# A change to a kernel

A Trainium2 kernel in raw Bass. Each change is traced through the code before it is run; then its result is given, and at the end why.

## The inputs

From the reference program:

~~~python
D_MODEL = 1024
BATCH = 1
SEQ = 512
DEPTH = 1
GRID_W = 64
CTX_LEN = 256
CTX_CHUNK = 64
N_MOD = 6
EPS = 1e-6
HG_HEADS = 8
HG_HEAD_K = 128
HG_HEAD_V = D_MODEL // HG_HEADS
HG_KEY = HG_HEADS * HG_HEAD_K
HG_VAL = HG_HEADS * HG_HEAD_V
GLA_HEADS = 4
GLA_KEY = D_MODEL // 2
GLA_VAL = D_MODEL
GLA_HEAD_K = GLA_KEY // GLA_HEADS
GLA_HEAD_V = GLA_VAL // GLA_HEADS
GLA_GATE_RANK = 16
GLA_GATE_NORMALIZER = 16.0
IN_SIZES = (HG_KEY, HG_KEY, HG_KEY, HG_VAL, HG_VAL,
            GLA_KEY, GLA_KEY, GLA_VAL, GLA_VAL, GLA_GATE_RANK, GLA_GATE_RANK,
            D_MODEL, D_MODEL)
D_IN = 3 * HG_KEY + 2 * HG_VAL + 2 * GLA_KEY + 2 * GLA_VAL + 2 * GLA_GATE_RANK + 2 * D_MODEL
PEER_HEADS = 8
PEER_N_KEYS = 128
PEER_EXPERTS = PEER_N_KEYS * PEER_N_KEYS
PEER_QUERY_DIM = 256
PEER_SUB_DIM = PEER_QUERY_DIM // 2
PEER_TOPK = 16
PEER_BLOCK = 128
DEPTH_2 = 2
N_MIXERS = 2
N_MLA = (DEPTH_2 + 1) // 2
N_SSM = DEPTH_2 // 2
MLA_HEADS = 8
QK_NOPE = 128
QK_ROPE = 64
V_DIM = 128
def setup_inputs(seed=0):
    out = dict(first_inputs(seed))
    for name, value in second_inputs(seed + 1).items():
        if name != "x":
            out[name + "_2"] = value
    return out
def setup_inputs(seed=0):
    import zlib
    import numpy as np
    out = dict(_drawn_inputs(seed))
    spreads = {}
    factors = {'ctx': 3.577,
     'c_ctx': 5.181,
     'ada_b': 3.529,
     'hgrn_norm_g': 4.296,
     'gla_gk_w': 3.053,
     'gla_gk_b': 8.0,
     'gla_norm_g': 5.169,
     'norm_ffn_g': 8.0,
     'peer_wq': 3.45,
     'peer_k1': 3.535,
     'peer_k2': 3.52,
     'peer_u': 3.854,
     'peer_v': 3.451,
     'mla_q_norm_2': 8.0,
     'mla_kv_norm_2': 8.0,
     'ssm_log_dt_2': 61.936,
     'ssm_a_re_2': 64.0,
     'ssm_a_im_2': 56.2,
     'ssm_b_re_2': 64.0,
     'ssm_b_im_2': 64.0,
     'ssm_c_re_2': 64.0,
     'ssm_c_im_2': 64.0,
     'ssm_b_glu_2': 64.0,
     'mlp_b1_2': 8.0,
     'mlp_b2_2': 6.099,
     'mod_mix_b_2': 8.0,
     'mod_ffn_b_2': 5.087,
     'ln_mix_b_2': 3.738,
     'ln_ffn_b_2': 3.894}
    for name, (base, spread) in spreads.items():
        noise = np.random.default_rng([zlib.crc32(name.encode()), seed]).standard_normal(out[name].shape)
        drawn = base * np.exp(spread * noise) if base else spread * noise
        out[name] = jnp.asarray(drawn.astype(out[name].dtype))
    for name, factor in factors.items():
        out[name] = (out[name] * factor).astype(out[name].dtype)
    return out
~~~

## The kernel

This version passes the check below. Parts that the changes do not touch are left out, as marked.

~~~python
import concourse.bass as bass
from concourse import mybir
from contextlib import ExitStack
import math
import numpy as np
F32 = mybir.dt.float32
U32 = mybir.dt.uint32
I32 = mybir.dt.int32
F32R = mybir.dt.float32r
ALU = mybir.AluOpType
ACT = mybir.ActivationFunctionType
AXX = mybir.AxisListType.X
P = 128
T = 512
TC = 256
D = 1024
KT = D // P
# ... lines 18 to 24 left out
PEER_H, NKEY, TOPK = 8, 128, 16
TT = T // P
# ... lines 27 to 44 left out
    def do(self, ins):
        self.n += 1
        ins.then_inc(self.sem, 1)
# ... lines 48 to 51 left out
    def then(self, ins):
        self.do(ins)
        self.sync()
    def loop(self, n, per, body):
        at = self.n
# ... lines 57 to 67 left out
class Phase:
# ... lines 69 to 75 left out
    def sb(self, name, shape, dt=F32):
        return self.ctx.enter_context(self.nc.sbuf_tensor(f"{self.name}_{name}", shape, dt))
    def banks(self, name, n=1):
        return self.ctx.enter_context(self.nc.psum_tensor(f"{self.name}_{name}", [P, n * 512], F32))
    def sems(self, *names):
        out = [self.nc.alloc_semaphore(f"{self.name}_{n}") for n in names]
        SPENT.extend(out)
        return out if len(out) > 1 else out[0]
# ... lines 84 to 95 left out
class Modulation:
    def __init__(self, nc, K, ph, d, first, tiles, R, vecs, ring=None, rows=None, prod=None):
        self.nc, self.K, self.d, self.first, self.tiles, self.vecs = nc, K, d, first, tiles, vecs
        V = len(vecs)
        self.ring = ph.sb("mod_ring", [P, R, D]) if ring is None else ring
        self.rows = ph.sb("c_rows", [P, V, D]) if rows is None else rows
# ... lines 102 to 106 left out
        for n, (row, _) in enumerate(self.vecs):
# ... lines 108 to 111 left out
        V = len(self.vecs)
# ... lines 113 to 120 left out
        V = len(self.vecs)
# ... lines 122 to 126 left out
    def sum(self, act, n):
        for u, (_, at) in enumerate(self.vecs):
            V = len(self.vecs)
            act.wait_ge(*((self.multiplied, n + 1) if u == V - 1 else (self.silu, n + 2)))
            self.nc.scalar.activation(self.prod[:, u, :], self.prod[:, u, :], ACT.Copy,
                                      accum_out=self.K.mod[:, bass.ds(n + at, 1)]).then_inc(self.summed, 1)
    def finish(self, eng, V_):
        V, n = len(self.vecs), self.tiles
        st = Steps(eng, self.v)
        b = VEC["mod_b"][0] + self.first
        eng.wait_ge(self.summed, V * (n + 1))
        for _, at in self.vecs:
# ... lines 139 to 142 left out
def front(nc, K, d):
    MT, BY_ROWS = 16, 6
    order = [n for pair in zip(range(BY_ROWS, 2 * BY_ROWS), range(BY_ROWS)) for n in pair] + list(range(2 * BY_ROWS, MT))
    with Phase(nc, "front") as ph:
# ... lines 147 to 152 left out
        rows = ph.sb("c_rows", [P, 2, D])
# ... lines 154 to 309 left out
NPR = T // PR
def heads_phase(nc, K, d, name, w_dram, heads, vt, gate_norm, y, scan_scale, lora=False):
# ... lines 312 to 318 left out
    with Phase(nc, name) as ph:
# ... lines 320 to 327 left out
        hp, hcp = K.hp, K.hcp
        wp = ph.sb("w_parts", [P, 2, 2, KT * P], F32R)
# ... lines 330 to 348 left out
        if lora:
# ... lines 350 to 352 left out
            flat = state[:].rearrange("p d n v -> p (d n v)")
# ... lines 354 to 360 left out
        if hg:
            po = ph.banks("o_ps")
            o_ps = [po]
        else:
            o_ps = [pkv[:, u * T:(u + 1) * T] for u in range(vt)]
        ready = K.hg_ready if hg else ph.sems(*[f"w_ready{i}" for i in range(R)])
        (w_hi, w_lo, proj_done, stored, sig_done, key_done, ln_done, z_min, z_exp, dif_done, exp_done, prep_done, tr_done, tr_stored,
         s_done, mask_done, kv_done, state_done, q_exp, q_ready, o_done, osq_done, sum_done, sum_read, rstd_done, sg_done, sg_ready,
         y_done, v, a) = ph.sems(
# ... lines 370 to 372 left out
        h_full, h_hi, h_lo, gr_in, gr_hi, gr_lo, gr_done, gr_stored, zeroed = ph.sems(
# ... lines 374 to 404 left out
        def _(pe):
# ... lines 406 to 440 left out
            def kvs(h, dr):
# ... lines 442 to 448 left out
                first = NPR - 1 if dr == 0 else 0
# ... lines 450 to 587 left out
        def _(act):
            A = nc.scalar.activation
            st = Steps(act, a)
            def high(m):
                if m < heads * NW:
                    act.wait_ge(ready[m % R], 16 * (m // R + 1))
                    A(wp[:, m % 2, 0, :], ring[m % R], ACT.Copy).then_inc(w_hi, 1)
# ... lines 595 to 616 left out
            def log_sigmoid(H, dr):
                act.wait_ge(z_min, 2 * H + dr + 1)
                st.then(A(na[:], na[:], ACT.Exp))
                A(na[:], na[:], ACT.Ln, bias=1.0).then_inc(ln_done, 1)
# ... lines 621 to 643 left out
            def squares(h):
                for u in range(vt):
# ... lines 646 to 648 left out
                    A((osq, rstd)[u][:], o_ps[u][:, 0:T], ACT.Square).then_inc(osq_done, 1)
            def root(h):
                act.wait_ge(sum_done, h + 1)
                A(rstd[:], psc[:], ACT.Ln, scale=1.0 / (P * vt), bias=EPS).then_inc(sum_read, 1)
                act.wait_ge(sum_read, h + 1)
                A(rstd[:], rstd[:], ACT.Exp, scale=-0.5).then_inc(rstd_done, 1)
            def gates(h):
# ... lines 656 to 659 left out
            if hg:
                high(0)
                for src, dst in ((K.h, hp), (K.hc, hcp)):
                    for k in range(KT):
                        act.wait_ge(h_full, (0 if dst is hp else KT) + k + 1)
# ... lines 665 to 744 left out
        def _(dve):
# ... lines 746 to 805 left out
            def query_decay(h):
                dve.wait_ge(q_exp, h + 1)
                V.tensor_tensor(q_dec[:], q_dec[:], q_sb[:].unsqueeze(1).to_broadcast([P, 2, T]), ALU.mult).then_inc(q_ready, 1)
# ... lines 809 to 825 left out
            def gates(h):
# ... lines 827 to 837 left out
            if hg:
                def modulated(n):
                    src, gain, shift = ((K.h, K.gs_mix, 0), (K.hc, K.gs_ctx, MOD_TILES))[n // KT]
                    k = n % KT
                    V.tensor_scalar(src[:, k, :], src[:, k, :], gain[:, k:k + 1], K.mod[:, shift + k:shift + k + 1], ALU.mult,
                                    ALU.add).then_inc(h_full, 1)
                def first_low(m):
                    dve.wait_ge(w_hi, m + 1)
                    V.tensor_tensor(wp[:, m, 1, :], ring[m], wp[:, m, 0, :].bitcast(F32), ALU.subtract).then_inc(w_lo, 1)
# ... lines 847 to 906 left out
def mix_out(nc, K, d, yp, merged, merged_lo, merged_hi, ring):
    SIG, BRANCH, WO = (0, 2 * KT), (KT, 3 * KT), 4 * KT
    TILES, BANKS, AHEAD, SPARE = 5 * KT, 6, 3, 28
    with Phase(nc, "mix_out") as ph:
        raw, ready = K.out_slots.raw, K.out_slots.ready
        R = WeightSlots.R
        wp = ph.sb("w_parts", [P, 4, 2, KT * P], F32R)
# ... lines 914 to 921 left out
        (x_in, w_hi, w_lo, used, y_hi, y_lo, sig_done, gated, product_done, m_full, m_hi, m_lo, x_done, sq_done, sq_added, sum_done,
         a) = ph.sems(
# ... lines 924 to 960 left out
        def _(g):
            G = nc.gpsimd
            g.dma_start(M.rows[:, 0, :], d["c_rows"][0].partition_broadcast(P)).then_inc(M.rows_in, 16)
# ... lines 964 to 1016 left out
        def _(act):
            A = nc.scalar.activation
            st = Steps(act, a)
            def high(n):
# ... lines 1021 to 1025 left out
                A(wp[:, n % 4, 0, :], raw[:, n % R, :], ACT.Copy).then_inc(w_hi, 1)
# ... lines 1027 to 1077 left out
        def _(dve):
            V = nc.vector
            def low(n):
# ... lines 1081 to 1083 left out
                V.tensor_tensor(wp[:, n % 4, 1, :], raw[:, n % R, :], wp[:, n % 4, 0, :].bitcast(F32), ALU.subtract).then_inc(w_lo, 1)
# ... lines 1085 to 1143 left out
def parts_product(nc, out, w, x, ks, start, stop, wait=None):
    for k in ks:
        if wait is not None:
            wait(k)
        for n, (a, b) in enumerate(((0, 0), (0, 1), (1, 0))):
            last = nc.tensor.matmul(out, w(a, k), x(b, k), start=start and k == ks[0] and n == 0,
                                    stop=stop and k == ks[-1] and n == 2)
    return last
# ... lines 1152 to 1159 left out
        for s in range(self.R):
            sp.dma_start(self.raw[:, s, :], w(s)).then_inc(self.ready[s], 16)
U_HEAD = 6
# ... lines 1163 to 1168 stand in the diff
        self.d, self.raw = d, raw
        self.ready = [nc.alloc_semaphore(f"peer_raw_in{i}") for i in range(self.R)]
        SPENT.extend(self.ready)
    def tile(self, p):
        if p < QU:
            h, j = divmod(p, 2 + U_HEAD)
            return self.d["peer_wq"][2 * h + j] if j < 2 else self.d["peer_u"][h * U_HEAD + j - 2]
        if p < FRONT:
            return self.d["peer_u"][p - 2 * PEER_H]
        return self.d["peer_v"][p - FRONT]
# ... lines 1179 to 1181 left out
        for p in range(self.R):
            self.load(sp, p)
def u_place(n):
# ... lines 1185 to 1206 stand in the diff
            n = math.prod(shape)
            at[0] += n
            return flat[:, at[0] - n:at[0]]
        q_sb = part(2, T).rearrange("p (s t) -> p s t", s=2)
        full = part(2, T).rearrange("p (s t) -> p s t", s=2)
        rest = part(TT, 2 * P).rearrange("p (t n) -> p t n", t=TT)
        val = part(2, TT, NK).rearrange("p (s t n) -> p s t n", s=2, t=TT)
        idx = part(2, TT, NK).bitcast(U32).rearrange("p (s t n) -> p s t n", s=2, t=TT)
        idxf = part(2, TT, NK).rearrange("p (s t n) -> p s t n", s=2, t=TT)
        cand = part(TT, NK, NK).rearrange("p (t a b) -> p t a b", t=TT, a=NK)
        pick = part(TT, NK, NK).rearrange("p (t a b) -> p t a b", t=TT, a=NK)
        top = part(TT, NK).rearrange("p (t n) -> p t n", t=TT)
        topi = part(TT, NK).bitcast(U32).rearrange("p (t n) -> p t n", t=TT)
# ... lines 1220 to 1229 stand in the diff
                       rows=flat[:, 3 * quarter:3 * quarter + D].rearrange("p (s t) -> p s t", s=1),
                       prod=flat[:, 3 * quarter + D:3 * quarter + 2 * D].rearrange("p (s t) -> p s t", s=1))
        banks = ph.banks("banks", 8)
        a_ps = banks[:, 0:2 * T]
        q_ps = banks[:, 2 * T:4 * T]
# ... lines 1235 to 1240 stand in the diff
            return banks[:, b * T:(b + 1) * T]
        e_done, h_hi, h_full, h_lo = ph.sems("e_done", "h_hi", "h_full", "h_lo")
        ORDER = list(range(1, KT)) + [0]
        (keys_in, w_hi, w_lo, v_lo, used, q_done, q_stored, s_done, s_read, a_done, gelu_done, cst, logit_done,
         exp_done, sel_done, tr_done, tr_stored, rows_done, cols_done, g_done, g_stored, weighted, p_hi, p_lo, o_done, v, passed) = ph.sems(
            "keys_in", "w_hi", "w_lo", "v_lo", "tile_used", "q_done", "q_stored", "scores_done", "scores_read", "a_done",
# ... lines 1247 to 1262 stand in the diff
            sp.dma_start(keys[:], d["peer_keys"]).then_inc(keys_in, 16)
            def store(n):
                sp.wait_ge(gelu_done, n + 1)
                sp.dma_start(acts[n], stage[:, n % 4, :]).then_inc(stored[n % 4], 16)
            def load_pair(n):
# ... lines 1268 to 1271 left out
                sp.dma_start(act_in_sb[:, n % 4, :], acts[n]).then_inc(act_in[n % 4], 16)
                sp.wait_ge(slab_out[n // 32], 16 * TT)
                sp.dma_start(gate_in_sb[:, n % 4], g_h[n]).then_inc(gate_in[n % 4], 16)
# ... lines 1275 to 1293 left out
                sp.wait_ge(v_lo, V_TILES - R + s + 1)
                sp.dma_start(ring.raw[:, s, :], d["mla_win"][s]).then_inc(K.win_in[s], 16)
        @block.gpsimd
# ... lines 1297 to 1306 stand in the diff
            for s in range(MG):
                g.dma_start(M.ring[:, s, :], d["w_mod"][48 + s]).then_inc(M.ready[s], 16)
            M.start_mul(g, nc.gpsimd)
# ... lines 1310 to 1324 left out
        def _(pe):
            def weights(p):
                return lambda a, k: wp[:, p % 2, a, k * P:(k + 1) * P]
# ... lines 1328 to 1352 left out
                    last.then_inc(s_done, 1)
            def up(n):
                p = u_place(n)
# ... lines 1356 to 1363 stand in the diff
                pe.wait_ge(cols_done, g + 1)
                if g >= 2:
                    pe.wait_ge(g_stored, g - 1)
                for t in range(G):
                    last = nc.tensor.matmul(g_ps[:, b * 1024 + t * P:b * 1024 + (t + 1) * P], rows[:, b, t, :], cols[:, b, t, :],
# ... lines 1369 to 1371 left out
            for h in range(PEER_H):
# ... lines 1373 to 1376 left out
                    query(h, 1)
                up(n)
# ... lines 1379 to 1384 stand in the diff
            n += AHEAD - 1
            pe.wait_ge(sel_done, 1)
            pe.wait_ge(q_stored, 2 * PEER_H)
            pe.wait_ge(s_read, 2 * PEER_H)
            for w in range(3):
                for t in range(TT):
                    last = nc.tensor.transpose(t_ps[:, w * T + t * P:w * T + (t + 1) * P], sel[:, w, t, :], K.ident[:])
# ... lines 1392 to 1395 left out
            for tt in range(TT):
# ... lines 1397 to 1401 left out
                for j in range(TAILS[tt]):
                    up(n)
                    n += 1
            assert n == U_TILES
            for n in range(V_TILES):
# ... lines 1407 to 1409 left out
                for k in range(KT):
                    if n == 0 and k == 2:
# ... lines 1412 to 1418 stand in the diff
                    elif k == KT - 1:
                        last.then_inc(used, 1)
            for i, k in enumerate((0, 2, 4, 6, 7)):
# ... lines 1422 to 1425 left out
                last = nc.tensor.matmul(o_ps(0), K.ones[:], K.h[:, k, :], start=i == 0, stop=i == 4)
            last.then_inc(sum_done, 1)
        @block.scalar
        def _(act):
            A = nc.scalar.activation
            def high(p):
# ... lines 1432 to 1434 left out
                A(wp[:, p % 2, 0, :], ring.raw[:, p % R, :], ACT.Copy).then_inc(w_hi, 1)
# ... lines 1436 to 1441 left out
            def up(n):
                p = u_place(n)
# ... lines 1444 to 1450 stand in the diff
                if n >= 2:
                    act.wait_ge(used, FRONT + n - 1)
                A(pp[:, n % 2, 0, :], wact[:, n % 2, :], ACT.Copy).then_inc(p_hi, 1)
            def gate(g):
                b, at = g % 2, g % groups
                act.wait_ge(g_done, g + 1)
                if g >= groups and at == 0:
                    for s in slab_out:
                        act.wait_ge(s, 16 * (g // groups))
                A(slab[:, :, at * G:(at + 1) * G].rearrange("p i t -> p t i"),
                  g_ps[:, b * 1024:b * 1024 + G * P].rearrange("p (t i) -> p t i", t=G), ACT.Copy).then_inc(g_stored, 1)
            def parts_high(i):
                k = ORDER[i]
                g, b = K.gs_ffn[:, k:k + 1], K.mod[:, 24 + k:25 + k]
                act.wait_ge(e_done, i + 1)
                A(hp[:, 0, k, :], K.h[:, k, :], ACT.Identity, scale=g, bias=b).then_inc(h_hi, 1)
# ... lines 1467 to 1472 stand in the diff
            for i in range(1, KT):
                parts_high(i)
            n = 0
            for h in range(PEER_H):
# ... lines 1477 to 1482 stand in the diff
                up(n + j)
            n += AHEAD - 2
            act.wait_ge(logit_done, 1)
            A(sel[:, 2], sel[:, 2], ACT.Exp).then_inc(exp_done, 1)
            up(n)
            up(n + 1)
            n += 2
# ... lines 1490 to 1495 stand in the diff
                            act.dma_start(gates[tt][:, s * quarter:(s + 1) * quarter],
                                          flat[:, s * quarter:(s + 1) * quarter]).then_inc(slab_out[s], 16)
                    if between(g):
                        up(n)
                        n += 1
                for j in range(TAILS[tt]):
                    if n == U_TILES - 1:
# ... lines 1503 to 1524 left out
            A(K.h[:, 0, :], o_ps(0), ACT.Ln, scale=1.0 / D, bias=EPS).then_inc(root, 1)
# ... lines 1526 to 1529 left out
        def _(dve):
            V = nc.vector
            st = Steps(dve, v)
            def first_low(p):
                dve.wait_ge(w_hi, p + 1)
                V.tensor_tensor(wp[:, p, 1, :], ring.raw[:, p, :], wp[:, p, 0, :].bitcast(F32), ALU.subtract).then_inc(w_lo, 1)
# ... lines 1536 to 1540 left out
            def parts_low(i):
                k = ORDER[i]
                dve.wait_ge(h_hi, i + 1)
                dve.wait_ge(h_full, i + 1)
                V.tensor_tensor(hp[:, 1, k, :], full[:, i % 2, :], hp[:, 0, k, :].bitcast(F32), ALU.subtract).then_inc(h_lo, 1)
# ... lines 1546 to 1556 left out
            def top16(src, values, indices, n):
# ... lines 1558 to 1564 left out
                for t in range(TT):
                    st.do(V.max(values[:, t, 8:16], rest[:, t, 0:n]))
                st.sync(passed)
# ... lines 1568 to 1573 stand in the diff
                    dve.wait_ge(s_done, 2 * h + s + 1)
                    dve.sem_inc(passed, 1)
                    top16(lambda t: s_ps[:, s * T + t * P:s * T + (t + 1) * P], val[:, s], idx[:, s], P)
                    V.tensor_copy(idxf[:, s], idx[:, s]).then_inc(s_read, 1)
                st.then(V.tensor_tensor(cand[:], val[:, 0].unsqueeze(3).to_broadcast([P, TT, NK, NK]),
                                        val[:, 1].unsqueeze(2).to_broadcast([P, TT, NK, NK]), ALU.add))
                dve.sem_inc(passed, 1)
                top16(lambda t: cand[:, t].rearrange("p a b -> p (a b)"), top, topi, NK * NK)
                last = V.tensor_tensor(sel[:, 2, :, at], top, top[:, :, 0:1].to_broadcast([P, TT, NK]), ALU.subtract)
                if h == PEER_H - 1:
# ... lines 1584 to 1586 left out
                st.then(V.tensor_copy(rc, rc_u))
                for s in range(2):
                    st.then(V.tensor_tensor(pick, rc[:, s].unsqueeze(3).to_broadcast([P, TT, NK, NK]),
# ... lines 1590 to 1616 stand in the diff
                if n == 0:
                    dve.wait_ge(slab_out[1], 16 * TT)
                if n >= 2:
                    dve.wait_ge(p_lo, n - 1)
                V.tensor_tensor(wact[:, n % 2, :], act_in_sb[:, n % 4, :], gate_in_sb[:, n % 4].rearrange("p b t -> p (b t)"),
                                ALU.mult).then_inc(weighted, 1)
            def act_low(n):
                dve.wait_ge(p_hi, n + 1)
                V.tensor_tensor(pp[:, n % 2, 1, :], wact[:, n % 2, :], pp[:, n % 2, 0, :].bitcast(F32), ALU.subtract).then_inc(p_lo, 1)
            def low(n):
                p = FRONT + n
                dve.wait_ge(w_hi, p + 1)
                V.tensor_tensor(wp[:, p % 2, 1, :], ring.raw[:, p % R, :], wp[:, p % 2, 0, :].bitcast(F32), ALU.subtract).then_inc(v_lo, 1)
# ... lines 1630 to 1639 left out
            for k in range(KT):
                dve.wait_ge(o_done, k + 1)
                V.scalar_tensor_tensor(out=K.x[:, k, :], in0=o_ps(k), scalar=K.mod[:, 40 + k:41 + k],
                                       in1=K.x[:, k, :], op0=ALU.mult, op1=ALU.add).then_inc(x_done, 1)
            dve.wait_ge(M.v, 1)
            for s in range(4):
                st.do(V.tensor_scalar(K.ops[:, s, :], K.mod[:, 48 + 24 * s + 8:48 + 24 * s + 24], 1.0, None, ALU.add))
            st.sync()
def lay_out_peer(w):
    u = w["peer_u"][0].reshape(NKEY, NKEY, KT, P)
    return {
# ... lines 1651 to 1656 stand in the diff
    so, sf, sn = 2 * l, 2 * l + 1, 2 * l + 2
    last_ln = out is not None
    HT = FF // P // 2
# ... lines 1660 to 1664 left out
    TILES = NEXT + (0 if last_ln else KT)
# ... lines 1666 to 1668 left out
    BANKS, AHEAD, GROUP, SPARE = 6, 3, 3, 28
# ... lines 1670 to 1673 left out
    with Phase(nc, f"ffn{l}") as ph:
# ... lines 1675 to 1677 left out
        wp = ph.sb("w_parts", [P, 4, 2, KT * P], F32R)
# ... lines 1679 to 1686 left out
        bias = ph.sb("bias", [P, 2, KT])
# ... lines 1688 to 1693 left out
        (w_hi, w_lo, used, src_hi, src_lo, act_read, dve_read, hid, scaled, small, g) = ph.sems(
            "w_hi", "w_lo", "tile_used", "src_hi", "src_lo", "act_read", "dve_read", "hidden_lo", "x_scaled", "small", "g")
        (half_done, half_sum, shift_ready, cent, sq_done, sq_added, rest_done, sum_done, sq_sum, dsq_done, delta_ready, var_done,
         rstd_ready, z_done, e_done, h_hi, h_full, h_lo, x_new, v, a) = ph.sems(
            "half_done", "half_sum", "shift_ready", "centered", "sq_done", "sq_added", "rest_done", "sum_done",
            "sq_sum", "dsq_done", "delta_ready", "var_done", "rstd_ready", "z_done", "e_done", "h_hi", "h_full", "h_lo", "x_new", "v", "a")
        stored = ph.sems("stored")
        if S is not None:
            prm_in, angles_ready, functions_done = ph.sems("prm_in", "angles_ready", "functions_done")
# ... lines 1703 to 1752 left out
        def _(pe):
            M = nc.tensor.matmul
            def product(m, n, src, chunk=0, chunks=1, wait=None, between=None):
# ... lines 1756 to 1799 left out
            for k in range(GLU):
                product(k, k, hp, wait=source_ready if k == 0 else None)
            for k in range(KT):
                product(OUT + k, OUT + k, hidden if l else hp, wait=gated_ready if l and k == 0 else None,
                        between=(lambda: half_mean(0)) if k == 4 else None)
            statistics(0)
            for h in range(2):
# ... lines 1807 to 1810 left out
                for k in range(KT):
                    for c in range(2):
                        product(W2[h] + 2 * k + c, N_DOWN[h] + k, hidden, c, 2,
                                wait=None if k else (lambda kk: pe.wait_ge(hid, h * HT + kk + 1)),
                                between=(lambda: half_mean(1)) if h and k == 4 and c == 0 else None)
# ... lines 1816 to 1864 left out
        def _(act):
            A = nc.scalar.activation
            st = Steps(act, a)
            def high(m):
# ... lines 1869 to 1873 left out
                A(wp[:, m % 4, 0, :], raw[:, m % R, :], ACT.Copy).then_inc(w_hi, 1)
# ... lines 1875 to 1879 left out
            def half_mean(j):
                act.wait_ge(half_sum, j + 1)
                A(shift[:], s1[:], ACT.Copy, scale=2.0 / D).then_inc(shift_ready, 1)
            def statistics(j):
                act.wait_ge(sum_done, j + 1)
                A(rest[:], s1[:], ACT.Copy, scale=1.0 / D).then_inc(delta_ready, 1)
# ... lines 1886 to 1890 left out
            def normalized(j, parts):
                if j == 0:
                    act.wait_ge(small, 1)
                for k in range(KT):
                    act.wait_ge(e_done, j * KT + k + 1)
                    A(parts[:, 0, k, :], K.h[:, k, :], ACT.Identity, scale=gain[:, j, k:k + 1], bias=bias[:, j, k:k + 1]).then_inc(h_hi, 1)
                    if k >= 2:
                        act.wait_ge(h_lo, j * KT + k - 1)
                    A(buf[:, k % 2, :], K.h[:, k, :], ACT.Identity, scale=gain[:, j, k:k + 1], bias=bias[:, j, k:k + 1]).then_inc(h_full, 1)
            def relu(h, i):
# ... lines 1901 to 1904 left out
                A(buf[:, i % 2, :], bank(n), ACT.Relu, bias=K.vec[:, b1 + h * HT + i:b1 + h * HT + i + 1]).then_inc(act_read, 1)
            def sigmoid(k):
# ... lines 1907 to 1910 left out
                A(buf[:, k % 2, :], bank(k), ACT.Sigmoid, bias=K.vec[:, bg:bg + 1]).then_inc(act_read, 1)
            def parts_of_source(ks):
                for k in ks:
                    A(hp[:, 0, k, :], K.h[:, k, :], ACT.Copy).then_inc(src_hi, 1)
# ... lines 1915 to 1962 left out
            for h in range(2):
# ... lines 1964 to 1978 left out
                for k in range(KT):
                    high(W2[h] + 2 * k + AHEAD)
                    if h == 0:
# ... lines 1982 to 1986 left out
                        A(sq[:, k % 2, :], K.x[:, k, :], ACT.Identity, scale=ALPHA, bias=gb2[:, k:k + 1]).then_inc(scaled, 1)
# ... lines 1988 to 1999 left out
            if last_ln:
                for k in range(KT):
                    act.wait_ge(e_done, KT + k + 1)
                    A(K.x[:, k, :], K.h[:, k, :], ACT.Identity, scale=gains[1][0][:, k:k + 1], bias=gains[1][1][:, k:k + 1]).then_inc(x_new, 1)
# ... lines 2004 to 2008 left out
        def _(dve):
            V = nc.vector
            st = Steps(dve, v)
            def low(m):
# ... lines 2013 to 2015 left out
                V.tensor_tensor(wp[:, m % 4, 1, :], raw[:, m % R, :], wp[:, m % 4, 0, :].bitcast(F32), ALU.subtract).then_inc(w_lo, 1)
            def residual_tile(j, k):
# ... lines 2018 to 2021 left out
                gate = K.ops[:, (so, sf)[j], 8 + k:9 + k]
# ... lines 2023 to 2028 left out
                else:
                    V.scalar_tensor_tensor(out=xk, in0=acc(bank(n)), scalar=gate, in1=xk, op0=ALU.mult, op1=ALU.add).then_inc(dve_read, 1)
# ... lines 2031 to 2048 left out
            def statistics(j):
# ... lines 2050 to 2053 left out
                V.scalar_tensor_tensor(out=rstd[:], in0=s2[:], scalar=1.0 / D, in1=rstd[:], op0=ALU.mult, op1=ALU.subtract).then_inc(var_done, 1)
# ... lines 2055 to 2067 left out
            def normalized(j, parts):
                scale(j, 0)
                for k in range(KT):
# ... lines 2071 to 2073 left out
                    dve.wait_ge(h_full, j * KT + k + 1)
# ... lines 2075 to 2155 left out
            def parts_of_source(ks):
                for k in ks:
                    dve.wait_ge(src_hi, k + 1)
                    V.tensor_tensor(hp[:, 1, k, :], K.h[:, k, :], hp[:, 0, k, :].bitcast(F32), ALU.subtract).then_inc(src_lo, 1)
# ... lines 2160 to 2237 left out
    K.slots.ahead = not last_ln
# ... lines 2239 to 2247 left out
        st.then(V.scalar_tensor_tensor(out=ang, in0=n, scalar=-c, in1=ang, op0=ALU.mult, op1=ALU.add))
# ... lines 2249 to 2251 left out
    st.then(V.scalar_tensor_tensor(out=out, in0=n, scalar=-TWO_PI, in1=out, op0=ALU.mult, op1=ALU.add))
    st.then(V.tensor_scalar(out, out, PI_IN, -PI_IN, ALU.min, ALU.max))
QN = 192 ** -0.5
def mla(nc, K, d, hp):
    H, U, W = 8, 8 * TT, 2 * 256 + 128 + 128
    ZT = 5
    with Phase(nc, "mla") as ph:
# ... lines 2259 to 2271 left out
        wp = ph.sb("w_parts", [P, 2, 2, W], F32R)
# ... lines 2273 to 2281 left out
        banks = ph.banks("banks", 8)
        zw_first = ph.sems("z_w_first_lo")
        (small, zw_hi, zw_lo, e_done, h_hi, h_full, h_lo, z_done, pos_in, ang_done, trig_done, rope_done, sq_done, sum_done, rstd_ready,
         lat_full, lat_hi, lat_lo, kpe_done, cst, g, v, a) = ph.sems(
            "small", "z_w_hi", "z_w_lo", "e_done", "h_hi", "h_full", "h_lo", "z_done", "pos_in", "angle_done", "trig_done", "rope_done",
            "sq_done", "sum_done", "rstd_ready", "latent_full", "latent_hi", "latent_lo", "kpe_done", "consts", "g", "v", "a")
        wt_in = ph.sems("wt_in0", "wt_in1")
        (wt_hi, wt_lo, p_done, q_stored, qp_stored, s_done, masked, max_done, exp_done, prob_done, t_done, t_stored, o_done, o_hi, o_stored) = ph.sems(
# ... lines 2290 to 2334 left out
        def _(pe):
# ... lines 2336 to 2393 left out
            def weights(n):
                qt = n % TT
                pe.wait_ge(prob_done, n + 1)
                if n:
                    pe.wait_ge(t_stored, n)
                for k in range(qt + 1):
                    last = nc.tensor.transpose(tr[:, k * P:(k + 1) * P], prob[:, n % 3, k * P:(k + 1) * P], K.ident[:])
                last.then_inc(t_done, 1)
# ... lines 2402 to 2435 left out
        def _(act):
# ... lines 2437 to 2441 left out
            def normalized(k):
                act.wait_ge(e_done, k + 1)
                shift = K.mod[:, 48 + k:49 + k]
                A(hp[:, 0, k, :], K.x[:, k, :], ACT.Identity, scale=gain[:, k:k + 1], bias=shift).then_inc(h_hi, 1)
                if k >= 2:
                    act.wait_ge(h_lo, k - 1)
                A(buf[:, k % 2, :], K.x[:, k, :], ACT.Identity, scale=gain[:, k:k + 1], bias=shift).then_inc(h_full, 1)
            def wt_high(h):
# ... lines 2450 to 2452 left out
                A(wp[:, h % 2, 0, :], wts[:, h % 2, :], ACT.Copy).then_inc(wt_hi, 1)
# ... lines 2454 to 2462 left out
            def exp(n):
                w = (n % TT + 1) * P
                act.wait_ge(max_done, n + 1)
                A(prob[:, n % 3, 0:w], prob[:, n % 3, 0:w], ACT.Exp, scale=QN, bias=stat[:, n % 3, 1:2],
                  accum_out=sm[:, n % 3, :]).then_inc(exp_done, 1)
# ... lines 2468 to 2473 left out
            def store_out(h):
                act.wait_ge(o_done, TT * (h + 1))
                A(hp[:, 0, h, :], op[h % 2], ACT.Copy).then_inc(o_hi, 1)
# ... lines 2477 to 2610 left out
    K.slots.ahead = True
# ... lines 2612 to 2635 left out
    S = Consts()
    S.cp = table("s_cp", [P, 2, NST, SL + 1, 16])
    S.bp = table("s_bp", [P, 2, NST, SL, 16])
    S.cb = table("s_cb", [P, 2, NST, LB])
    S.ca = table("s_ca", [P, 2, NST, LA])
    S.a = table("s_a", [P, 2, NST])
    S.mag = table("s_mag", [P, NST])
    S.du = table("s_du", [P, NST])
    S.steps = table("s_steps", [P, LB])
# ... lines 2645 to 2896 left out
def build(nc, d, out):
    SPENT.clear()
    with ExitStack() as ctx:
        K = Consts()
        K.nc = nc
# ... lines 2902 to 2906 left out
        K.x = keep(ctx, "x", [P, KT, T])
        K.h = keep(ctx, "h", [P, KT, T])
        K.vec = keep(ctx, "vec", [P, NVEC])
        K.mod = keep(ctx, "modv", [P, MOD_TILES + 16])
        K.ops = keep(ctx, "ops", [P, 4, 16])
        K.gs_mix = keep(ctx, "gs_mix", [P, KT])
        K.gs_ctx = keep(ctx, "gs_ctx", [P, KT])
        K.gs_ffn = keep(ctx, "gs_ffn", [P, KT])
        K.ones = keep(ctx, "ones", [P, P])
        K.ident = keep(ctx, "ident", [P, P])
        K.lb = keep(ctx, "lb", [P, 16])
        K.oml = keep(ctx, "oml", [P, 16])
# ... lines 2919 to 2921 left out
        K.win_in = [nc.alloc_semaphore(f"mla_win_in{s}") for s in range(WeightSlots.R)]
# ... lines 2923 to 2949 left out
        with nc.sbuf_tensor("h_parts0", [P, 2, KT, T], F32R) as hp:
# ... lines 2951 to 2956 left out
        with nc.sbuf_tensor("h_parts1", [P, 2, KT, T], F32R) as hp:
# ... lines 2958 to 2963 left out
def lay_out(inp):
# ... lines 2965 to 2969 left out
    order = {
# ... lines 2971 to 2979 left out
        "inv_freq": np.tile(inv, 4).reshape(P, 1),
# ... lines 2981 to 2989 left out
    at = np.cumsum([0, 1024, 1024, 1024, 1024, 1024, 512, 512, 1024, 1024, 16, 16, 1024, 1024])
    hq, ff, fb, hi, hg, gq, gk, gv, gg, _, _, mh, mg = [wi[:, at[i]:at[i + 1]] for i in range(13)]
# ... lines 2992 to 3014 left out
~~~

## The check

Each version is built for the chip and then run in the instruction-level simulator with its race detector on. The run must end, and the outputs must be finite and agree with the reference within bounds. A version can fail by a data race, a semaphore race, a deadlock, NaN or inf, wrong values, a read of memory that it has not written, or a refusal by the build. The simulator fills memory that was never written with NaN and refuses most reads of bytes that still belong to an earlier tile. The race detector takes semaphore waits and drains, with what follows from them, as order. Queue order serves between TensorE's matmuls and transposes, except in the row-tile case below; on another engine it does not order a compute instruction's write after an earlier compute instruction's read, whatever the distance. It also counts as data races, when nothing orders them, two engines on one PSUM bank and 32-partition quadrant, reads included; two matmuls from different row tiles of one tiling mode into one bank and quadrant; and two Pool instructions in which different Q7 cores both read or both write the same 16 partitions, the cores being counted from each operand's start partition. A wait on an engine's compute instruction covers its earlier compute instructions. Most reads of SBUF or PSUM bytes last written under another tensor's name are refused, padding included.

## Change 1, to the kernel above

~~~diff
--- before.py
+++ after.py
@@ -1163,6 +1163,9 @@
 QU = PEER_H * (2 + U_HEAD)
 U_TILES = V_TILES = NKEY
 FRONT = 2 * PEER_H + U_TILES
+FEW = 64
+DENSE = T - FEW
+PT = DENSE // TT
 class PeerRing:
     R = 4
     def __init__(self, nc, raw, d):
@@ -1185,22 +1188,44 @@
     return n // U_HEAD * (2 + U_HEAD) + 2 + n % U_HEAD if n < PEER_H * U_HEAD else n + 2 * PEER_H
 def peer(nc, K, d, ring, hp):
     NK, G, R = TOPK, 8, PeerRing.R
-    groups = P // G
-    gates = nc.dram_tensor("peer_gates", (TT, P, NKEY * P), F32, kind="Internal").ap()
-    acts = nc.dram_tensor("peer_acts", (U_TILES, P, T), F32, kind="Internal").ap()
-    g_h = gates.rearrange("b p (i t) -> i p b t", t=P)
+    groups = PT // G
+    gates = nc.dram_tensor("peer_gates", (TT, P, NKEY * PT), F32, kind="Internal").ap()
+    acts = nc.dram_tensor("peer_acts", (U_TILES, P, DENSE), F32, kind="Internal").ap()
+    g_h = gates.rearrange("b p (i t) -> i p b t", t=PT)
+    HALF = TOPK // 2
+    CALLS = PEER_H * HALF
+    OWN, EXTRA = 4, 4
+    u_rows = d["peer_u_rows"]
+    v_rows = d["peer_v"].rearrange("j i d -> (j i) d")
     with Phase(nc, "peer") as ph:
         ph.sb("h_parts_memory", [P, 2, KT, T], F32R)
         wp = ph.sb("w_parts", [P, 2, 2, KT * P], F32R)
-        pp = ph.sb("act_parts", [P, 2, 2, T], F32R)
-        slab = ph.sb("slab", [P, NKEY, P])
+        pp = ph.sb("act_parts", [P, 2, 2, DENSE], F32R)
+        slab = ph.sb("slab", [P, NKEY, PT])
         sel = ph.sb("sel", [P, 3, TT, P])
         selt = ph.sb("selt", [P, 3, T])
         cols = ph.sb("cols", [P, 2, G, NKEY])
         iota = ph.sb("iota", [P, NKEY])
         keys = ph.sb("keys", [P, 2, NKEY])
-        stage = K.h[:, 0:4, :]
-        rows = K.h[:, 4:8, :].rearrange("p (b x) t -> p b (x t)", b=2).rearrange("p b (g i) -> p b g i", g=G)
+        few_rows = ph.sb("few_rows", [P, OWN, D])
+        few_idx = ph.sb("few_idx", [P, PEER_H, TOPK], U32)
+        few_dot = ph.sb("few_dot", [P, CALLS])
+        few_act = ph.sb("few_act", [P, CALLS])
+        few_gate = ph.sb("few_gate", [P, PEER_H, HALF])
+        few_w = ph.sb("few_w", [P, CALLS])
+        fold = ph.sb("fold", [P, FEW])
+        stage = K.h[:, 0:4, 0:DENSE]
+        rows_flat = K.h[:, 4:8, :].rearrange("p (b x) t -> p b (x t)", b=2)
+        rows = rows_flat.rearrange("p b (g i) -> p b g i", g=G)
+        def few_slot(c):
+            j = c % 8 if c < 7 * 8 else c % OWN
+            if j < OWN:
+                return few_rows[:, j, :]
+            return cols[:, j - OWN].rearrange("p g i -> p (g i)") if j < OWN + 2 else rows_flat[:, j - OWN - 2, :]
+        def few_landed(c):
+            if c < 7 * 8:
+                return few_in[c % 8], 16 * (c // 8 + 1)
+            return few_in[c % OWN], 16 * (7 + (c - 7 * 8) // OWN + 1)
         flat = slab[:].rearrange("p i t -> p (i t)")
         at = [0]
         def part(*shape):
@@ -1220,10 +1245,11 @@
         rc_u = part(2, TT, NK).bitcast(U32).rearrange("p (s t n) -> p s t n", s=2, t=TT)
         rc = part(2, TT, NK).rearrange("p (s t n) -> p s t n", s=2, t=TT)
         total = part(2, TT * PEER_H).rearrange("p (s t) -> p s t", s=2)
-        quarter = NKEY // 4 * P
+        few_x = part(KT, 2, FEW).rearrange("p (k r t) -> p k r t", k=KT, r=2)
+        quarter = NKEY // 4 * PT
         act_in_sb = flat[:, 0:quarter // 2].rearrange("p (s t) -> p s t", s=4)
         gate_in_sb = flat[:, quarter // 2:quarter].rearrange("p (s b t) -> p s b t", s=4, b=TT)
-        wact = flat[:, quarter:quarter + 2 * T].rearrange("p (s t) -> p s t", s=2)
+        wact = flat[:, quarter:quarter + 2 * DENSE].rearrange("p (s t) -> p s t", s=2)
         MG = 3
         M = Modulation(nc, K, ph, d, 48, 4 * 24, MG, [(2, 48)],
                        ring=flat[:, 2 * quarter:2 * quarter + MG * D].rearrange("p (s t) -> p s t", s=MG),
@@ -1235,6 +1261,7 @@
         s_ps = banks[:, 4 * T:6 * T]
         t_ps = banks[:, 2 * T:5 * T]
         g_ps = banks[:, 2 * T:6 * T]
+        few_ps = banks[:, 6 * T:8 * T]
         first_banks = (6, 7, 2, 3, 4, 5, 0, 1)
         def o_ps(k):
             b = first_banks[k]
@@ -1247,16 +1274,19 @@
             "gelu_done", "consts", "logit_done", "exp_done", "sel_done", "trans_done", "trans_stored", "rows_done", "cols_done",
             "g_done", "g_stored", "weighted", "act_hi", "act_lo", "o_done", "v", "passed")
         x_done, sq_done, paired, sum_done, root = ph.sems("x_done", "sq_done", "squares_paired", "sum_done", "root")
+        few_x_done, few_x_turned, few_idx_done, few_idx_in, few_dotted, few_act_done, few_gate_in, few_added, few_copied = ph.sems(
+            "few_x_done", "few_x_turned", "few_idx_done", "few_idx_in", "few_dotted", "few_act_done", "few_gate_in", "few_added", "few_copied")
+        few_in = ph.sems(*[f"few_in{i}" for i in range(OWN + EXTRA)])
         stored = ph.sems(*[f"act_stored{i}" for i in range(4)])
         slab_out = ph.sems(*[f"slab_out{i}" for i in range(4)])
         act_in = ph.sems(*[f"act_in{i}" for i in range(4)])
         gate_in = ph.sems(*[f"gate_in{i}" for i in range(4)])
         block = ph.block()
         EARLY = PEER_H * U_HEAD
-        AHEAD = 5
-        TAILS = (8, 8, 8, 11)
+        AHEAD = 7
+        TAILS = (8, 8, 8, 9)
         def between(g):
-            return g % 8 in (0, 1, 3, 4, 6)
+            return g % 7 in (0, 1, 3, 4, 6)
         assert EARLY + AHEAD + sum(TAILS) + TT * sum(between(g) for g in range(groups)) == U_TILES
         @block.sync
         def _(sp):
@@ -1297,10 +1327,59 @@
         def _(g):
             nc.gpsimd.iota(iota[:], [[1, NKEY]], base=0, channel_multiplier=0,
                            allow_small_or_imprecise_dtypes=True).then_inc(cst, 1)
+            def spread_idx(h):
+                g.wait_ge(few_idx_done, h + 1)
+                g.dma_start(few_idx[FEW:P, h, 0:HALF], few_idx[0:FEW, h, HALF:TOPK]).then_inc(few_idx_in, 16)
+            def spread_gates():
+                g.wait_ge(sel_done, 1)
+                gate = sel[0:FEW, 2, 0, :].rearrange("p (h k) -> p h k", k=TOPK)
+                g.dma_start(few_gate[FEW:P], gate[:, :, HALF:TOPK]).then_inc(few_gate_in, 16)
+            def fetch_up(c):
+                h, j = divmod(c, HALF)
+                if j == 0:
+                    g.wait_ge(few_idx_in, 16 * (h + 1))
+                if c == 0:
+                    g.wait_ge(h_full, KT)
+                    g.wait_ge(few_x_done, KT)
+                if c >= 8:
+                    g.wait_ge(few_dotted, c - (8 if c < 7 * 8 + OWN else OWN) + 1)
+                nc.gpsimd.indirect_dma_start(few_slot(c), None, u_rows,
+                                             bass.IndirectOffsetOnAxis(ap=few_idx[:, h, j:j + 1], axis=0)).then_inc(few_landed(c)[0], 16)
+            def fetch_down(c):
+                h, j = divmod(c, HALF)
+                if c < OWN:
+                    g.wait_ge(few_dotted, CALLS - OWN + c + 1)
+                else:
+                    g.wait_ge(few_added, c - OWN + 1)
+                nc.gpsimd.indirect_dma_start(few_slot(CALLS + c), None, v_rows,
+                                             bass.IndirectOffsetOnAxis(ap=few_idx[:, h, j:j + 1], axis=0)).then_inc(few_landed(CALLS + c)[0], 16)
             for p in range(2, FRONT):
                 g.wait_ge(w_hi, p + 1)
                 nc.gpsimd.tensor_tensor(wp[:, p % 2, 1, :], ring.raw[:, p % R, :], wp[:, p % 2, 0, :].bitcast(F32),
                                         ALU.subtract).then_inc(w_lo, 1)
+                h, at = divmod(p - 12, 8)
+                if 0 <= h < PEER_H and at == 0:
+                    spread_idx(h)
+                if 0 <= h < PEER_H - 1 and 2 <= at < 6:
+                    fetch_up(8 * h + 2 * (at - 2))
+                    fetch_up(8 * h + 2 * (at - 2) + 1)
+                if p == 70:
+                    for c in range(7 * 8, 7 * 8 + OWN):
+                        fetch_up(c)
+                if p == 75:
+                    for c in range(7 * 8 + OWN, CALLS):
+                        fetch_up(c)
+                if p == 76:
+                    spread_gates()
+                for tt in range(TT):
+                    tail = 2 * PEER_H + EARLY + AHEAD + sum(TAILS[:tt]) + (tt + 1) * sum(between(g) for g in range(groups))
+                    if p == tail - 2:
+                        for c in range(16 * tt, 16 * tt + OWN):
+                            fetch_down(c)
+                    if 1 <= p - tail < 7:
+                        c = 16 * tt + OWN + 2 * (p - tail - 1)
+                        fetch_down(c)
+                        fetch_down(c + 1)
             g.wait_ge(slab_out[2], 16 * TT)
             g.wait_ge(slab_out[3], 16 * TT)
             g.dma_start(M.rows[:, 0, :], d["c_rows"][2].partition_broadcast(P)).then_inc(M.rows_in, 16)
@@ -1356,8 +1435,13 @@
                 pe.wait_ge(w_lo, p + 1)
                 if n >= 2:
                     pe.wait_ge(gelu_done, n - 1)
-                parts_product(nc, a_ps[:, n % 2 * T:(n % 2 + 1) * T], weights(p), lambda a, k: hp[:, a, k, :], range(KT), True,
+                parts_product(nc, a_ps[:, n % 2 * T:n % 2 * T + DENSE], weights(p), lambda a, k: hp[:, a, k, FEW:T], range(KT), True,
                               True).then_inc(used, 1)
+            def turn_few():
+                pe.wait_ge(few_x_done, KT)
+                for k in range(KT):
+                    last = nc.tensor.transpose(few_ps[:, k * P:(k + 1) * P], few_x[:, k].rearrange("p r t -> p (r t)"), K.ident[:])
+                last.then_inc(few_x_turned, 1)
             def gate(g):
                 b = g % 2
                 pe.wait_ge(rows_done, g + 1)
@@ -1379,6 +1463,8 @@
                 scores(h)
                 for j in range(1, U_HEAD):
                     up(n + j)
+                if h == 0:
+                    turn_few()
                 n += U_HEAD
             for j in range(AHEAD - 1):
                 up(n + j)
@@ -1412,7 +1498,11 @@
                         pe.wait_ge(g_stored, TT * groups)
                     if n == 0 and k == 6:
                         pe.wait_ge(gelu_done, U_TILES)
-                    last = parts_product(nc, o_ps(k), lambda a, _: wp[:, p % 2, a, k * P:(k + 1) * P], lambda a, _: pp[:, n % 2, a, :],
+                    if n == 0:
+                        if k == 0:
+                            pe.wait_ge(few_copied, 2)
+                        nc.tensor.matmul(o_ps(k)[:, 0:FEW], few_rows[:, 0, k * P:(k + 1) * P], fold[:], start=True, stop=True)
+                    last = parts_product(nc, o_ps(k)[:, FEW:T], lambda a, _: wp[:, p % 2, a, k * P:(k + 1) * P], lambda a, _: pp[:, n % 2, a, :],
                                          (0,), n == 0, n == V_TILES - 1)
                     if n == V_TILES - 1:
                         last.then_inc(o_done, 1)
@@ -1444,7 +1534,7 @@
                 act.wait_ge(used, p + 1)
                 if n >= 4:
                     act.wait_ge(stored[n % 4], 16 * (n // 4))
-                A(stage[:, n % 4, :], a_ps[:, n % 2 * T:(n % 2 + 1) * T], ACT.Gelu).then_inc(gelu_done, 1)
+                A(stage[:, n % 4, :], a_ps[:, n % 2 * T:n % 2 * T + DENSE], ACT.Gelu).then_inc(gelu_done, 1)
                 high(p + 2)
             def act_high(n):
                 act.wait_ge(weighted, n + 1)
@@ -1467,6 +1557,9 @@
                 if i >= 2:
                     act.wait_ge(h_lo, i - 1)
                 A(full[:, i % 2, :], K.h[:, k, :], ACT.Identity, scale=g, bias=b).then_inc(h_full, 1)
+            def few_rows_of(k):
+                A(few_x[:, k], K.h[:, k, 0:FEW].unsqueeze(1).to_broadcast([P, 2, FEW]), ACT.Identity, scale=K.gs_ffn[:, k:k + 1],
+                  bias=K.mod[:, 24 + k:25 + k]).then_inc(few_x_done, 1)
             high(0)
             parts_high(0)
             high(1)
@@ -1477,6 +1570,9 @@
                 store_q(h, 0)
                 store_q(h, 1)
                 for j in range(U_HEAD):
+                    if h == 0 and j == 1:
+                        for k in range(KT):
+                            few_rows_of(k)
                     up(n + j)
                 n += U_HEAD
             for j in range(AHEAD - 2):
@@ -1490,6 +1586,9 @@
             for tt in range(TT):
                 for g in range(groups):
                     gate(tt * groups + g)
+                    if tt == 0 and g == 9:
+                        act.wait_ge(few_dotted, CALLS)
+                        A(few_act[:], few_dot[:], ACT.Gelu).then_inc(few_act_done, 1)
                     if g == groups - 1:
                         act.wait_ge(g_stored, (tt + 1) * groups)
                         for s in range(4):
@@ -1568,6 +1667,27 @@
                 for t in range(TT):
                     st.do(V.max_index(indices[:, t, 8:16], values[:, t, 8:16], rest[:, t, 0:n]))
                 st.sync()
+            def few_dots(cs):
+                for c in cs:
+                    if c == 0:
+                        dve.wait_ge(few_x_turned, 1)
+                    dve.wait_ge(*few_landed(c))
+                    V.scalar_tensor_tensor(out=few_slot(c), in0=few_slot(c), scalar=1.0, in1=few_ps, op0=ALU.mult, op1=ALU.mult,
+                                           accum_out=few_dot[:, c:c + 1]).then_inc(few_dotted, 1)
+            def few_add(cs):
+                for c in cs:
+                    dve.wait_ge(*few_landed(CALLS + c))
+                    w = few_w[:, c:c + 1]
+                    if c:
+                        dve.wait_ge(few_added, c)
+                        V.scalar_tensor_tensor(out=few_ps, in0=few_slot(CALLS + c), scalar=w, in1=few_ps, op0=ALU.mult,
+                                               op1=ALU.add).then_inc(few_added, 1)
+                    else:
+                        V.tensor_scalar(few_ps, few_slot(CALLS + c), w, None, ALU.mult).then_inc(few_added, 1)
+            def few_weights():
+                dve.wait_ge(few_gate_in, 16)
+                dve.wait_ge(few_act_done, 1)
+                st.then(V.tensor_tensor(few_w[:], few_act[:], few_gate[:].rearrange("p h j -> p (h j)"), ALU.mult))
             def head(h):
                 at = slice(h * NK, (h + 1) * NK)
                 for s in range(2):
@@ -1590,27 +1710,47 @@
                                             iota[:, 0:NK].unsqueeze(1).unsqueeze(1).to_broadcast([P, TT, NK, NK]), ALU.is_equal))
                     st.then(V.tensor_tensor(pick, pick, idxf[:, s].unsqueeze(2).to_broadcast([P, TT, NK, NK]), ALU.mult))
                     st.then(V.tensor_reduce(sel[:, s, :, at], pick, AXX, ALU.add))
+                V.scalar_tensor_tensor(out=few_idx[0:FEW, h, :], in0=sel[0:FEW, 1, 0, at], scalar=float(NKEY), in1=sel[0:FEW, 0, 0, at],
+                                       op0=ALU.mult, op1=ALU.add).then_inc(few_idx_done, 1)
+            V.tensor_tensor(fold[:], K.ident[:, 0:FEW], K.ident[:, FEW:P], ALU.add).then_inc(few_copied, 1)
             for h in range(PEER_H):
                 head(h)
+                if h:
+                    few_dots(range(8 * (h - 1), 8 * h))
             dve.wait_ge(exp_done, 1)
             e = sel[:, 2].rearrange("p t (h k) -> p (t h) k", k=NK)
             st.then(V.tensor_reduce(total[:, 0, :], e, AXX, ALU.add))
             st.then(V.reciprocal(total[:, 1, :], total[:, 0, :]))
             V.tensor_tensor(e, e, total[:, 1, :].unsqueeze(2).to_broadcast([P, TT * PEER_H, NK]), ALU.mult).then_inc(sel_done, 1)
+            dve.wait_ge(sel_done, 1)
+            st.do(V.tensor_copy(few_gate[0:FEW], sel[0:FEW, 2, 0, :].rearrange("p (h k) -> p h k", k=NK)[:, :, 0:HALF]))
             for w in range(3):
                 dve.wait_ge(tr_done, w + 1)
                 V.tensor_copy(selt[:, w, :], t_ps[:, w * T:(w + 1) * T]).then_inc(tr_stored, 1)
             dve.wait_ge(tr_stored, 3)
-            for g in range(TT * groups):
+            def one_hot(g):
                 b = g % 2
                 if g >= 2:
                     dve.wait_ge(g_done, g - 1)
+                first = FEW + g * G
                 V.tensor_tensor(rows[:, b], iota[:].unsqueeze(1).to_broadcast([P, G, NKEY]),
-                                selt[:, 0, g * G:(g + 1) * G].unsqueeze(2).to_broadcast([P, G, NKEY]), ALU.is_equal).then_inc(rows_done, 1)
+                                selt[:, 0, first:first + G].unsqueeze(2).to_broadcast([P, G, NKEY]), ALU.is_equal).then_inc(rows_done, 1)
                 for t in range(G):
-                    one = slice(g * G + t, g * G + t + 1)
+                    one = slice(first + t, first + t + 1)
                     last = V.tensor_scalar(cols[:, b, t, :], iota[:], selt[:, 1, one], selt[:, 2, one], ALU.is_equal, ALU.mult)
                 last.then_inc(cols_done, 1)
+            for tt in range(TT):
+                for g in range(groups):
+                    one_hot(tt * groups + g)
+                    if tt == 0 and g == 3:
+                        few_dots(range(7 * 8, 7 * 8 + OWN))
+                    if tt == 0 and g == 8:
+                        few_dots(range(7 * 8 + OWN, CALLS))
+                    if tt == 0 and g == 11:
+                        few_weights()
+                few_add(range(16 * tt, 16 * tt + 16))
+            dve.wait_ge(few_added, CALLS)
+            V.tensor_copy(few_rows[:, 0, :], few_ps).then_inc(few_copied, 1)
             def weigh(n):
                 dve.wait_ge(act_in[n % 4], 16 * (n // 4 + 1))
                 dve.wait_ge(gate_in[n % 4], 16 * (n // 4 + 1))
@@ -1651,6 +1791,7 @@
         "peer_keys": np.ascontiguousarray(np.stack([w["peer_k1"][0].T, w["peer_k2"][0].T], 1)),
         "peer_wq": _tiles(w["peer_wq"][0]),
         "peer_u": np.ascontiguousarray(u.transpose(1, 3, 2, 0)).reshape(NKEY, P, D),
+        "peer_u_rows": np.ascontiguousarray(w["peer_u"][0].reshape(NKEY, NKEY, D).transpose(1, 0, 2)).reshape(NKEY * NKEY, D),
         "peer_v": np.ascontiguousarray(w["peer_v"][0].reshape(NKEY, NKEY, D).transpose(1, 0, 2)),
     }
 def ffn(nc, K, d, l, hp, out=None, S=None):
~~~

### Trace

**Step 1. The diff, hunk by hunk.**
- Constants: FEW = 64, DENSE = 448, PT = 112.
- `peer` set-up: groups = 14. `gates`, `acts`, `pp`, `slab` and `stage` shrink. New SBUF: `few_rows`, `few_idx`, `few_dot`, `few_act`, `few_gate`, `few_w`, `fold`. `few_slot` also names halves of `cols` and of `K.h[:, 4:8, :]`.
- `few_x`: 1024 floats in `flat`. `few_ps`: PSUM banks 6 and 7.
- New semaphores; AHEAD 7, TAILS (8, 8, 8, 9), `between` modulo 7.
- Pool: index spread, gate spread, gathers of up and down rows.
- PE: `up` covers columns 64 to 511. `turn_few` is added, and a fold matmul goes into each output bank.
- ACT: Gelu on 448 columns, `few_rows_of`, `few_act`.
- DVE: `few_dots`, `few_add`, `few_weights`, `few_idx`, `fold`, shifted `one_hot`, final copy.
- Layout: `peer_u_rows`.

**Step 2. Counts.** EARLY is 48, AHEAD 7, and the tails sum to 33. `between` holds for 10 of 14 groups, times 4 gives 40. 48 + 7 + 33 + 40 = 128 = U_TILES, so the assert holds. One-hot groups: 56 groups of 8 from `first = FEW + g * G`. The last is 64 + 440 = 504, ending at 512. This agrees with DENSE.

**Step 3. Room in `flat`.** The slab has 128 × 112 = 14336 floats. The printed parts before `few_x` come to about 6,000 with the small ones, and `few_x` adds 1024, so the total stays well below 14336. `quarter` = 3584. The modulation ring starts at 7168 and ends at 10240. `rows` starts at 10752 and `prod` ends at 12800. `act_in_sb` is 4 × 448 = 1792 = quarter / 2, and the gate view is the same. All fit.

**Step 4. PSUM banks 6 and 7.** `turn_few` writes eight 128-column transposes, four per bank. `few_dots` waits `few_x_turned` before reading, and has one PSUM tensor input only. `few_add` c = 0 overwrites `few_ps` on DVE. Its weight `few_w` needs `few_act`, which needs `few_dotted` at 64, so the earlier reads are done. Later `few_add` calls wait `few_added, c`. The final copy waits for CALLS = 64 and PE waits `few_copied, 2` before the fold matmul. Does the dense group's start flag at n = 0 destroy the fold columns? The Trainium skill's PSUM page says that a first matmul clears bits and not data, and later matmuls name only columns 64 to 511. The sums in columns 0 to 63 stay.

**Step 5. Gathers over `K.h[:, 4:8, :]` and `cols`.** `fetch_up(0)` waits `h_full, KT` and `few_x_done, KT`, so the last ACT reads of `K.h` precede the first gather. At c = 8 it waits `few_dotted` of 1, and so on. Calls 48 to 55 are read after `head(7)`, and the `st.then` steps that follow order them before `one_hot(0)` writes `rows` and `cols`. From c = 56 only `few_rows` is used. This closes.

**Step 6. The low columns of `K.h[:, 0:4, :]`.** `stage = K.h[:, 0:4, 0:DENSE]` covers columns 0 to 447 of tiles 0 to 3. `few_rows_of(k)` reads `K.h[:, k, 0:FEW]`, columns 0 to 63 of tile k. Those are the same bytes for k = 0 to 3. The ACT order for h = 0 is:
- `store_q(0, 0)`, `store_q(0, 1)`;
- j = 0: `up(0)`, which runs `A(stage[:, n % 4, :], ..., ACT.Gelu)` with n = 0, writing `K.h[:, 0, 0:448]`;
- j = 1: the added branch, `few_rows_of(0)` to `few_rows_of(7)`, then `up(1)`.

Question: does `few_rows_of(0)` still find the normalised input in tile 0? It does not: `up(0)` has put Gelu results there, and nothing restores them. `few_x[:, 0]` becomes gain × Gelu + shift for 128 of the 1024 model dimensions of the first 64 tokens. Their dots in `few_dots` are then wrong.

**Step 7. Order of those accesses.** Is `few_rows_of(0)` even ordered after the Gelu of `up(0)`? `few_rows_of` has no wait. Between them stands only `high(4)`, whose wait lines are left out. ACT never waits on `gelu_done` in the printed lines.

Now the write after read: `few_rows_of(1)` reads `K.h[:, 1, 0:64]` and `up(1)` then writes `stage[:, 1, :]`. `up(1)` waits `act.wait_ge(used, p + 1)` with p = `u_place(1)` = 3, that is, used 4. For n = 1 the `stored` wait does not apply. What does PE need before that increment? `pe.wait_ge(w_lo, 4)`. `w_lo` 4 comes from Pool after `w_hi` 4, which ACT gave in `high(3)`. `high(p + 2)` runs in `up(0)` as `high(4)`, so `high(3)` comes before that, within the prologue or `store_q`. That is ahead of `few_rows_of`. The `gelu_done` wait in PE's `up` starts only at n = 2.

PE waits `few_x_done` only in `turn_few`, which it issues after its `up(5)`. The chain behind used 4 therefore contains no completion of any `few_rows_of`.

**Step 8. Further trips.** `up(2)`: p = 4, PE needs `w_lo` 5, from `high(4)` in `up(0)`, and `gelu_done` 1 from `up(0)`. Both come before `few_rows_of`, so the read of tile 2 against the write of `stage[:, 2, :]` is open as well. `up(3)`: p = 5 needs `w_hi` 6 from `high(5)`, issued in `up(1)` after the reads. That wait covers them, and tile 3 closes. Two write-after-read pairs, tiles 1 and 2, remain ordered by ACT queue position alone. The check states that on an engine other than TensorE queue order does not order a write after an earlier read, whatever the distance.

**Step 9. Remaining places.** `few_act` waits `few_dotted, CALLS` at g = 9, and DVE has issued `few_dots(60..63)` after g = 8, so ACT's `gate(8)` does not block it. `few_weights` reads `few_gate` behind `few_gate_in` and later `g_done` waits. The fold matmul reads `few_rows[:, 0, :]`, copied after `few_added` reaches 64. No earlier failure appears here.

**Step 10. Weighing.** Two faults come from placing `few_rows_of` after `up(0)` over shared bytes. One is an unordered read and overwrite of `K.h` tiles 1 and 2 on ACT, with tile 0 open the other way too. The other is certain wrong data in tile 0, which would appear only in the final comparison. The race is met during the run, in the first head. The forecast is a data race, with wrong values as the second possibility if the detector were to accept the ACT order.

Verdict before the run: it fails with a data race (chance of passing: 5 in 100).

### Result

The version failed with a data race.

~~~text
RaceCondition: Single-core race (core 0)
READ(h) without proper synchronization with prior op WRITE(h) which is Activation instruction #652, but this READ is only synchronized with Activation instructions through #649.
Prior Instruction I-18681 : ACT Activation wait:S[peer_tile_used]>=3 out=[dt.float32@h_set:[[4096, 128], [1, 448]]] in=[dt.float32@peer_banks_set:[[4096, 128], [1, 448]], 0, 1, 0] func=ActivationFunctionType.Gelu  update:S[peer_gelu_done]++1
Current Instruction I-18685 : ACT Activation out=[dt.float32@peer_slab_set+5952:[[14336, 128], [1, 128]]] in=[dt.float32@h_set:[[4096, 128], [0, 2], [1, 64]], dt.float32@modv_set+24:[[160, 128], [1, 1]], dt.float32@gs_ffn_set:[[8, 128], [1, 1]], 0] func=ActivationFunctionType.Identity  update:S[peer_few_x_done]++1
~~~

## Trying a fix

Steps 6 to 8 found it: Gelu I-18681 of `up(0)` writes `K.h` tile 0, and `few_rows_of(0)`, I-18685, then reads it; #652 is not covered. The copies must precede every stage write, with a `few_x_done` wait between, which also closes tiles 1 and 2.

~~~diff
--- before.py
+++ after.py
@@ -1566,4 +1566,6 @@
             for i in range(1, KT):
                 parts_high(i)
+            for k in range(KT):
+                few_rows_of(k)
             n = 0
             for h in range(PEER_H):
@@ -1571,7 +1573,6 @@
                 store_q(h, 1)
                 for j in range(U_HEAD):
-                    if h == 0 and j == 1:
-                        for k in range(KT):
-                            few_rows_of(k)
+                    if h == 0 and j == 0:
+                        act.wait_ge(few_x_done, KT)
                     up(n + j)
                 n += U_HEAD
~~~

After `parts_high(7)` all eight `e_done` counts have been waited for, so the copies read finished input. The wait for 8 completions stands before the first Gelu write and covers tiles 0 to 3. The copies wait for nothing, so no cycle arises, and `few_x` ends at float 6976, below the modulation ring at 7168. The remaining risk is a second fault in the gathers or the fold, which the early stop has hidden. Chance of passing: 73 in 100.

The patched version passed the check.

The run confirms that the moved copies and the wait close the race and leave values within bounds; it was not run on a chip. "The copies must precede every stage write" is too wide: `stage` covers tiles 0 to 3 only, so `few_rows_of(4)` to `few_rows_of(7)` need not, and each of the other four must precede only the writes of its own tile. The moved loop cures the fault. The added wait is likely redundant: `up(0)` waits for `used` 3 before its Gelu, and that count likely follows a `high(2)` in left-out `store_q` lines, which ACT issues after the moved copies.

## Why change 1 failed

The rule is the check's: on ACT only waits and drains, with what follows from them, order two accesses to the same bytes. Before the change the last ACT reads of `K.h` were those of `parts_high`, and the stage writes likely lay behind them through `h_full`, `h_lo` and `used`. The added reads came after the Gelu of `up(0)` had been issued over tile 0, and no wait that covers that Gelu stands before them. They also came after `high(3)` and `high(4)`, so that chain no longer covered the last reads of tiles 1 and 2.

A chip would likely be harmed too: the Trainium skill gives ScalarE a strict FIFO queue, and in that order tile 0 already holds Gelu results, so a semaphore alone would order the two accesses and leave the wrong values. Not run.

The trace in hindsight. The forecast was right. Step 6 decided it, and step 7 added that `few_rows_of` has no wait. The message names the read after write on tile 0. The trace put more weight on the overwrites of tiles 1 and 2, which the message does not report; by the printed waits they stand (`used` 4 and 5, with `gelu_done` 1). The second fault, Gelu values in `few_x[:, 0]`, follows from the same order and is absent from the patched version, which issues all eight copies before the first Gelu. The printed parts before `few_x`, put at about 6,000 in step 3, sum to 5952, as the message's offset shows. Step 7 rested on left-out lines for where `high(3)` is called.

To carry over. When a change adds a late read of a buffer that a later stage reuses as a view under another name, check whether an earlier trip of that stage has already overwritten the bytes, and whether a wait or a drain, or what follows from them, and not queue order on ScalarE alone, orders the two.
